# A change to a kernel

A Trainium2 kernel in Tile. Each change is traced through the code before it is run; then its result is given, and at the end why.

## The inputs

From the reference program:

~~~python
D_MODEL = 1024
BATCH = 1
SEQ = 256
DEPTH = 1
GRID_W = 64
CTX_LEN = 256
HEAD_DIM = 64
ROPE_THETA = 10000.0
NORM_EPS = 1e-6
F32 = jnp.float32
A_HEADS = 4
A_QK = HEAD_DIM
A_V = 2 * HEAD_DIM
A_QBLOCK = 128
B_HEADS = 4
B_DK = HEAD_DIM // 2
B_DV = HEAD_DIM
B_GATE_RANK = 16
B_GATE_TAU = 16.0
B_CHUNK = 64
C_HEADS = 4
C_DH = HEAD_DIM
NA_ROWS = 8
NA_COLS = 16
A_WIDTH = A_HEADS * A_V
B_WIDTH = B_HEADS * B_DV
C_WIDTH = C_HEADS * C_DH
MIX_WIDTH = A_WIDTH + B_WIDTH + C_WIDTH
IN_SIZES = (A_HEADS * 2 * A_QK, A_HEADS * 2 * A_QK, A_WIDTH,
            B_HEADS * B_DK, B_HEADS * B_DK, B_WIDTH, B_WIDTH, 2 * B_GATE_RANK,
            C_WIDTH, C_WIDTH, C_WIDTH)
IN_WIDTH = sum(IN_SIZES)
N_GROUPS = 4
EXPERTS_PER_GROUP = 8
N_EXPERTS = N_GROUPS * EXPERTS_PER_GROUP
TOP_K = 2
EXPERT_HIDDEN = 512
MOE_BLOCK = 128
DEPTH_2 = 2
CHUNK = 64
Q_BLOCK = 128
EPS = 1e-6
A_HEADS_2 = 8
A_NOPE = 64
A_ROPE = 32
A_VDIM = 64
A_QLORA = 256
A_KVLORA = 128
B_DIM = 64
POOL_CH = 64
def setup_inputs(seed=0):
    out = dict(first_inputs(seed))
    for name, value in second_inputs(seed + 1).items():
        if name != "x":
            out[name + "_2"] = value
    return out
def setup_inputs(seed=0):
    import zlib
    import numpy as np
    out = dict(_drawn_inputs(seed))
    spreads = {}
    factors = {'diff_sub_g': 3.909,
     'gla_b_decay': 3.305,
     'gla_norm_g': 5.83,
     'na_rel_bias': 50.343,
     'b_router_group': 7.248,
     'b_router_expert': 3.128,
     'q_norm_g_2': 3.09,
     'kv_norm_g_2': 3.105,
     'b_group_2': 8.0,
     'b_expert_2': 2.843,
     'final_g_2': 21.352,
     'pool_scale_2': 3.116}
    for name, (base, spread) in spreads.items():
        noise = np.random.default_rng([zlib.crc32(name.encode()), seed]).standard_normal(out[name].shape)
        drawn = base * np.exp(spread * noise) if base else spread * noise
        out[name] = jnp.asarray(drawn.astype(out[name].dtype))
    for name, factor in factors.items():
        out[name] = (out[name] * factor).astype(out[name].dtype)
    return out
~~~

## The kernel

This version passes the check below. Parts that the changes do not touch are left out, as marked.

~~~python
import math
from contextlib import ExitStack
import numpy as np
import concourse.bass as bass
import concourse.tile as tile
from concourse import mybir
from concourse._compat import with_exitstack
F32 = mybir.dt.float32
F32R = mybir.dt.float32r
I32 = mybir.dt.int32
AF = mybir.ActivationFunctionType
OP = mybir.AluOpType
# ... lines 13 to 31 left out
    def __init__(self, kind, first, n, at=0, spare=False):
        self.kind, self.first, self.n, self.at, self.spare = kind, first, n, at, spare
        self.width = 128 // n
def _plan(start, statics, wide, early, wides, pairs, late):
# ... lines 36 to 39 left out
    blocks = [Block("static", start + wide * i, wide) for i in range(lead)] + quads[:early]
    for r, halves in enumerate(wides):
        blocks += [Block("rank", r, 1, 128 * i) for i in range(halves)]
    blocks += [Block("rank", len(wides) + 2 * i, 2) for i in range(pairs)] + quads[early:]
    main = len(blocks)
    blocks += [Block("rank", len(cap) + 2 * i, 2, spare=True) for i in range(SPARE // 2)]
    return start, statics, lead, blocks, main, len(cap), cap
PLAN = {1: _plan(8, 4, 2, 3, (2, 1), 2, 2), 2: _plan(8, 8, 4, 0, (), 4, 4)}
def _layout_columns():
    sizes = [("qa", 512), ("ka", 512), ("va", 512), ("qb", 128), ("kb", 128), ("vb", 256), ("rb", 256),
             ("gb", 32), ("qn", 256), ("kn", 256), ("vn", 256)]
    cols, o = {}, 0
    for n, s in sizes:
        cols[n] = np.arange(o, o + s)
        o += s
    return cols
WIN_BLOCKS = ["kbqb", "vb", "rb", "ka0", "qa0", "ka1", "qa1", "va0", "va1", "kn", "qn", "vn"]
def _consts_main():
    i_ = np.arange(128)
    ident = np.eye(128)
# ... lines 60 to 77 left out
    return np.concatenate([ident, strict, iota1, rev8, pad], 1).astype(np.float32)
CM = {"ident": (0, 128), "strict": (128, 256), "iota1": (256, 512), "rev8": (512, 520), "key1": (520, 521),
# ... lines 80 to 82 left out
N_CM = 712
# ... lines 84 to 94 left out
    same = (u // 64) == (s // 64)
# ... lines 96 to 123 left out
    st = np.concatenate([s0, s1], 1)
# ... lines 125 to 135 left out
C2 = {"cos": (0, 256), "sin": (256, 512), "mla": (512, 896), "st": (896, 1280), "neg": (1280, 1664),
      "tri": (1664, 1792), "band": (1792, 1792 + 4 * 384)}
VEC = {}
def _vec_slots():
# ... lines 140 to 146 stand in the diff
N_VEC = _vec_slots()
def layout(inputs):
    g = {k: np.asarray(v) for k, v in inputs.items()}
    a = {}
# ... lines 151 to 155 left out
    bg = np.zeros((128, 2, 512), np.float32)
    bm = g["b_mod"][0].reshape(3, 4, 512)[1:]
    for i in range(4):
        bg[32 * i:32 * i + 2] = bm[None, :, i]
    a["bg"] = bg.reshape(128, 1024)
    cols = _layout_columns()
    order = {"kbqb": np.concatenate([cols["kb"], cols["qb"]]), "vb": cols["vb"], "rb": cols["rb"],
             "kn": cols["kn"], "qn": cols["qn"], "vn": cols["vn"]}
    for n in ("ka", "qa", "va"):
        order[n + "0"], order[n + "1"] = cols[n][:256], cols[n][256:]
    w = g["w_in"][0]
    a["win"] = np.stack([w[:, order[n]].reshape(8, 128, 256).transpose(1, 0, 2) for n in WIN_BLOCKS])
    wg = np.zeros((1024, 64), np.float32)
    wg[:, 0:16] = w[:, cols["gb"][:16]]
    wg[:, 32:48] = w[:, cols["gb"][16:]]
# ... lines 171 to 190 left out
    for l in range(2):
        w = g["w_in_2"][l]
        kr = np.tile(np.arange(384, 416), 4)
        blocks = [np.arange(0, 256), np.concatenate([np.arange(256, 384), kr])]
        blocks += [np.arange(416 + 256 * i, 416 + 256 * (i + 1)) for i in range(4)]
        win2.append(np.stack([w[:, b].reshape(8, 128, 256).transpose(1, 0, 2) for b in blocks]))
# ... lines 197 to 209 left out
    a["win2"], a["wuq2"], a["wsm2"] = np.stack(win2), np.stack(wuq2), np.stack(wsm2)
    a["wout2"] = g["w_out_2"].reshape(2, 2, 4, 128, 2, 512).transpose(0, 4, 1, 3, 2, 5).reshape(2, 4, 128, 4, 512)
    v = np.zeros((128, N_VEC), np.float32)
    def put(name, arr):
        o0, o1 = VEC[name]
        v[:arr.shape[0], o0:o1] = arr
    def col(vec):
        return vec.reshape(-1, 128).T
# ... lines 218 to 223 stand in the diff
    put("ggla", np.tile(g["gla_norm_g"][0], 2)[:, None])
    one = np.zeros((128, 1), np.float32)
    one[16] = one[48] = 1.0
    put("one", one)
    a["br"] = np.stack(br).reshape(1, 108)
    for l in range(2):
        put(f"n1g{l}", col(g["norm1_g_2"][l]))
        put(f"n2g{l}", col(g["norm2_g_2"][l]))
        put(f"qg{l}", col(g["q_norm_g_2"][l]))
        put(f"kvg{l}", col(g["kv_norm_g_2"][l]))
# ... lines 234 to 240 stand in the diff
    dc = np.clip(c[None, :] - c[:, None], -15, 15) + 15
    st = np.clip(c - 8, 0, 48)
    ok = (c[None, :] >= st[:, None]) & (c[None, :] < st[:, None] + 16)
    idx = np.where(ok, dr * 31 + dc, 15 * 31)
    rp = np.concatenate([g["na_rel_bias"][0].reshape(4, 15 * 31), np.full((4, 1), NEG, np.float32)], 1)
    a["bias"] = rp[:, idx].reshape(4, 2, 128, 256).transpose(2, 0, 1, 3)
    a["cm"], a["c1"], a["c2"] = _consts_main(), _consts_first(), _consts_second()
# ... lines 248 to 250 left out
class Stream:
    def __init__(self, nc, pool, slots, queue=None):
        self.nc, self.pool, self.free = nc, pool, list(slots)
        self.queue = queue or nc.sync
        self.specs, self.ready = [], []
        self.want, self.held = 0, []
        self.kinds = {}
    def unit(self, slot, dt=F32):
        u = Unit()
        u.slot = slot
        if self.kinds.get(slot, (None,))[0] != dt:
# ... lines 262 to 264 left out
    def add(self, src, dst=None):
        self.specs.append((src, dst))
    def pump(self):
        while self.specs:
            src, dst = self.specs[0]
            if dst is not None:
                self.queue.dma_start(dst, src)
                self.specs.pop(0)
                continue
            if not self.free:
                return
            if callable(src):
# ... lines 277 to 288 stand in the diff
    def reserve(self, n):
        self.want += n
    def borrow(self, dt=F32):
        return self.unit(self.held.pop(0), dt)
    def release(self, *units):
        for u in units:
            if self.want:
                self.want -= 1
                self.held.append(u.slot)
            else:
                self.free.append(u.slot)
        self.pump()
class K:
    pass
def _flat1(ap):
    n = len(ap.shape)
    ap = ap.rearrange("e p a b -> (e p) a b") if n == 4 else ap.rearrange("e p a -> (e p) a")
    return _flat(ap)
def _flat(ap):
    n = len(ap.shape)
# ... lines 309 to 313 left out
def hybrid_kernel(ctx: ExitStack, tc: tile.TileContext, A, out, dbg=None):
    nc = tc.nc
    pe, act, dve, pool = nc.tensor, nc.scalar, nc.vector, nc.gpsimd
    cons = ctx.enter_context(tc.tile_pool(name="cons", bufs=1))
    ringp = ctx.enter_context(tc.tile_pool(name="ringp", bufs=1))
    ctx.enter_context(tc.manual_schedule())
    def dump(name, ap):
        if dbg is not None and name in dbg:
            nc.gpsimd.dma_start(dbg[name], ap)
    def mark(label):
        if dbg is not None and "_mark" in dbg:
            dbg["_mark"](label)
    S = Stream(nc, ringp, range(RING - LENT - 1))
    lent = [S.unit(RING - LENT + i, F32R if i < 8 else F32) for i in range(LENT)]
    X = Unit()
    def take_x(u):
        X.u, X.t = u, u.t.rearrange("p (a d) -> p a d", a=2)
    take_x(S.unit(RING - LENT - 1))
    vecs = cons.tile([128, N_VEC], F32, name="vecs")
    cm = cons.tile([128, N_CM], F32, name="cm")
    S.add(A["vecs"], vecs)
    S.add(A["x"].rearrange("(a p) d -> p a d", p=128), X.t)
    S.add(A["cm"], cm)
    S.add(A["ctx"])
    S.add(_flat(A["wmod0"][0]))
    def stream_first(wgb, small):
        S.add(_flat(A["win"][0]))
        S.add(_flat(A["wgb"]), wgb)
        for u in range(1, 8):
            S.add(_flat(A["wmod0"][u]))
        for src, dst in small:
            S.add(src, dst)
        S.add(A["c1"])
        for b in range(1, 12):
            S.add(_flat(A["win"][b]))
            if 2 <= b < 10:
                S.add(A["wmod"][0, b - 2])
            if b == 9:
                S.add(A["bg"])
        S.add(_flat(A["bias"]))
        for u in range(8):
            S.add(A["wmod"][1, u])
        for u in range(4):
            S.add(_flat(A["wout"][u]))
    routes = {}
    def expert(R, u):
# ... lines 360 to 366 stand in the diff
        def get():
            if key not in routes:
                return None
            R = routes[key]
            ap = _flat1(src[bass.ds(expert(R, rank), 1)][(slice(None),) + sub])
            if rank < 2:
                return ap
            if "n" not in R.regs:
                nr = PLAN[key[0]][5]
                R.regs["n"] = nc.values_load(R.info[0:1, nr + SPARE + 1:nr + SPARE + 2], engines=[ENG.SP], min_val=0,
                                             max_val=32)
            return ap, R.regs["n"] > rank
        return get
    def add_moe(key, ups, dns, nu, nd):
        _, _, lead, blocks, NL, _, _ = PLAN[key[0]]
# ... lines 382 to 387 stand in the diff
        for p in range(NL + 1):
            if p < NL:
                add(p, ups, nu)
            if p > 0 and p != lead:
                add(p - 1, dns, nd)
            if p == lead - 1:
# ... lines 394 to 400 stand in the diff
                if b == 0:
                    S.add(A["c2"][:, 0:1792])
                if b == 1:
                    S.add(_flat(A["wuq2"][l]))
                    S.add(A["wsm2"][l])
            S.add(A["c2"][:, 1792:])
# ... lines 407 to 413 stand in the diff
        return cm[:, CM[n][0]:CM[n][1]]
    ident = cmc("ident")
    ones = cons.tile([128, 128], F32, name="ones")
    dve.memset(ones, 1.0)
# ... lines 418 to 432 left out
    def inv_root(wk, v, n, tag, tiles=None):
# ... lines 434 to 451 left out
    def transpose_cols(ps, src, dst, scale, bias, off):
        for dp in range(4):
            pt = bank(ps)
            for i in range(2):
                for a in range(2):
                    pe.transpose(pt[:, i * 256 + a * 128:i * 256 + (a + 1) * 128],
                                 src[:, a, (2 * dp + i) * 128:(2 * dp + i + 1) * 128], ident)
            for i in range(2):
# ... lines 460 to 462 left out
                if i == 0:
                    if bias is None:
                        act.activation(o, s, AF.Copy, scale=scale[:, dt:dt + 1])
                    else:
                        act.activation(o, s, AF.Identity, scale=scale[:, dt:dt + 1], bias=bias[:, dt:dt + 1])
                elif bias is None:
                    dve.tensor_scalar(o, s, scale[:, dt:dt + 1], None, op0=OP.mult)
                else:
                    dve.tensor_scalar(o, s, scale[:, dt:dt + 1], bias[:, dt:dt + 1], op0=OP.mult, op1=OP.add)
    TERMS = ((0, 0), (0, 1), (1, 0))
    def mm3(out, w, h, first, last, flip=False):
        for i, (pw, ph) in enumerate(TERMS):
# ... lines 475 to 477 left out
            pe.matmul(out, lhsT=a, rhs=b, start=first and i == 0, stop=last and i == 2, skip_group_check=True)
    def blk(t, a, hf):
        return t[:, a, hf * 512:(hf + 1) * 512]
    def inv_rms(wk, ss, n, shape, tag):
        r = wk.tile(shape, F32, name="rs" + tag)
        act.activation(r, ss, AF.Ln, scale=1.0 / n, bias=epst)
        act.activation(r, r, AF.Exp, scale=-0.5)
        return r
    BUFS = {"ps": 4, "tr": 2, "po": 2}
    def bank(ps, tag="ps"):
        return ps[tag].tile([128, 512], F32, name=tag, tag=tag, bufs=BUFS[tag])
    def banks(name):
# ... lines 490 to 493 left out
        E.ps = {"tr": low, "po": low, "ps": E.scores.enter_context(tc.tile_pool(name="psS" + name, bufs=1, space=PSUM))}
        return E
    def out_begin(ps, mixT, order):
        O = K()
        O.mixT, O.order, O.n = mixT, order, 0
        O.us = [S.take() for _ in range(4)]
        O.w = [u.t.rearrange("p (f c) -> p f c", f=4) for u in O.us]
        O.po = bank(ps, "tr")
# ... lines 502 to 507 left out
    def out_part(O, n):
        out_mm(O, O.po, 0, slice(0, 512), range(O.n, n))
# ... lines 510 to 529 left out
        R.mm = lambda: tag("mm", bufs=4 - R.nh)
# ... lines 531 to 668 left out
    def first_phase():
        with ExitStack() as es:
            wk = es.enter_context(tc.tile_pool(name="wkA", bufs=1))
# ... lines 672 to 679 left out
            lam = spareq[:, 256:384].rearrange("p (a b) -> p a b", a=2)
# ... lines 681 to 694 left out
            blocks = []
# ... lines 696 to 725 left out
            xn = b1.t.rearrange("p (a d) -> p a d", a=2)
# ... lines 727 to 765 left out
            def h_piece(dt):
                hf = wh.tile([128, 512], F32, name="hf", bufs=2)
                for i in range(2):
                    sl = slice(i * 256, (i + 1) * 256)
                    act.activation(hf[:, sl], xrs[dt // 4][:, dt % 4, sl], AF.Identity, scale=G1[:, dt, i:i + 1],
                                   bias=modT[:, 0, dt, i:i + 1])
# ... lines 772 to 1032 left out
            def g_step(i):
                for d in range(2):
# ... lines 1035 to 1041 left out
                    if i < 3:
                        last = 64 * j + (63 if d == 0 else 0)
# ... lines 1044 to 1080 left out
            bias = Unit()
# ... lines 1082 to 1226 left out
            last = proj_t(vnt, 0)
# ... lines 1228 to 1257 left out
    def moe_phase(kind, l, R, final=None):
        _, _, lead, blocks, NL, NR, _ = PLAN[kind]
        NS = NR + SPARE
        hid = 512 if kind == 1 else 256
        nf = hid // 128
        uw = 2 * hid
        nh = uw // 512
        key = (kind, l)
        with ExitStack() as es:
            wx = es.enter_context(tc.tile_pool(name=f"wkX{kind}{l}", bufs=1))
            wk = es.enter_context(tc.tile_pool(name=f"wkM{kind}{l}", bufs=1))
            es.callback(R.es.close)
            mm, y = R.mm, R.y
            mark("route")
            scale = G2 if kind == 1 else vec(f"n2g{l}")
            bias = None
            if kind == 1:
                bias = wx.tile([128, 8], F32, name="bias2")
# ... lines 1276 to 1286 left out
            def sel_p(g):
                P = wk.tile([128, 2, 256], F32R, name="P")
                i = 2 * g
                while i < min(2 * g + 2, len(blocks)):
                    blk, m = blocks[i], 1
# ... lines 1292 to 1373 left out
            def place_units():
# ... lines 1375 to 1377 left out
                for a in range(2):
                    pe.transpose(pu[0:32, 128 + a * 128:256 + a * 128], rpm[:, a], ident)
# ... lines 1380 to 1384 left out
                act.activation(R.rT, pu[0:32, 128:384], AF.Copy)
# ... lines 1386 to 1393 left out
            def gates():
                dg = wx.tile(s4, F32, name="dg")
                dve.tensor_sub(dg, lg, gm.to_broadcast(s4))
# ... lines 1397 to 1401 left out
                dve.reduce_sum(pg.rearrange("p a x o -> p a (x o)"), dg.rearrange("p a g o -> p a (g o)"), axis=AX.X)
                w1 = wx.tile(s4, F32, name="w1")
                dve.tensor_scalar(w1, e2, 1.0, None, op0=OP.add)
                dve.tensor_mul(w1, w1, pg.to_broadcast(s4))
# ... lines 1406 to 1408 left out
                dve.tensor_mul(o1, o1, w1.to_broadcast(s8))
                dve.tensor_mul(o2, o2, e2.to_broadcast(s8))
# ... lines 1411 to 1415 left out
                dve.tensor_copy(R.Gf[:, :, :, 0], cmc("tok").rearrange("p (a o) -> p a o", o=1).to_broadcast([128, 2, 32]))
            def publish():
                pq = mm()
# ... lines 1419 to 1421 left out
                routes[key] = R
                S.pump()
            def tables():
                pq = mm()
                for a in range(2):
# ... lines 1427 to 1430 left out
                    pe.transpose(pq[0:32, 256 + a * 128:384 + a * 128], R.Gd[:, a], ident)
# ... lines 1432 to 1434 left out
                act.activation(R.gT, pq[0:32, 256:512], AF.Copy)
            def unit_gates():
                pw = mm()
# ... lines 1438 to 1442 left out
                dve.tensor_copy(R.G[:, :, :, 0], cmc("tok").rearrange("p (a o) -> p a o", o=1).to_broadcast([128, 2, NS]))
            st = {}
            per = 2 if kind == 1 else 4
            def shared(p):
                return p < len(blocks) and blocks[p].at > 0
            class Ring:
# ... lines 1449 to 1451 left out
                def units(self, p, tag, n):
                    if shared(p):
                        return self.kept.pop(tag)
                    if (p, tag) == (lead - 1, "down") and self.S is S:
                        return self.kept.pop("ahead")
                    us = [self.S.take() for _ in range(n)]
                    if (p, tag) == (lead - 2, "down") and self.S is S:
                        self.kept["ahead"] = [self.S.take() for _ in range(n)]
# ... lines 1460 to 1462 left out
                def done(self, p, us):
                    if not shared(p + 1):
                        self.S.release(*us)
                def up(self, p, dt, hf):
                    if dt % per == 0 and hf == 0:
                        self.us = self.units(p, ("up", dt), blocks[p].n)
# ... lines 1469 to 1471 left out
                    if dt % per == per - 1:
                        self.done(p, self.us)
                def down(self, p, f, hf):
# ... lines 1475 to 1480 stand in the diff
                    self.done(p, self.ds)
            def reload(p, slots):
                sub = Stream(nc, ringp, slots, pool)
                sub.kinds = S.kinds
                first = blocks[p].first
                es = [nc.values_load(R.info[0:1, u:u + 1], engines=[ENG.Pool], min_val=0, max_val=31)
                      for u in (first, first + 1)]
                ups, dns = (A["up1"], A["dn1"]) if kind == 1 else (A["gu2"][l], A["dn2"][l])
                for src, n in ((ups, 8 // per), (dns, nf // 2)):
                    for i in range(n):
                        for e in es:
                            sub.add(_flat1(src[bass.ds(e, 1)][:, i]))
                sub.pump()
                return Ring(sub)
            def pair_mm(out, x_of, ws, start, stop):
                w = 128 // len(ws)
                for e, wt in enumerate(ws):
                    pe.matmul(out[w * e:w * e + w], lhsT=x_of(w * e, w * e + w), rhs=wt, start=start, stop=stop)
            def up(p, src, hooks=()):
# ... lines 1500 to 1503 left out
                for h in hooks.get(-1, ()):
                    h()
                for dt in range(8):
                    for hf in range(nh):
                        pair_mm(pu[:, hf * 512:(hf + 1) * 512], lambda a, b: xg[:, dt, c + a:c + b], src.up(p, dt, hf),
                                dt == 0, dt == 7)
                    src.up_done(p, dt)
                    for h in hooks.get(dt, ()):
# ... lines 1512 to 1517 left out
            def tr(p):
                s = st[p]
                pt = mm()
                for f in range(nf):
                    pe.transpose(pt[:, f * 128:(f + 1) * 128], s.hd[:, f * 128:(f + 1) * 128], ident)
                s.hT = wk.tile([128, nf, 128], F32, name="hdT")
                act.activation(s.hT.rearrange("p f s -> p (f s)"), pt[:, 0:hid], AF.Copy)
                gt = grp[p // 2][1]
                s.gt, s.sm = gt[:, p % 2, 1:2], wk.tile([128, 256], F32R, name="sm", bufs=2)
                dve.tensor_scalar(s.sm, iota, gt[:, p % 2, 0:1], None, op0=OP.is_equal)
            def split_y(p, hf, pd):
                s = st[p]
                end = p == NL - 1 and hf == 1
                yh = wk.tile([128, 512], F32R, name="P" if end else "yh")
                yl = wk.tile([128, 512], F32R, name="xg" if end else "yl")
                if kind == 1:
                    dve.scalar_tensor_tensor(pd, pd, s.gt, gmod[:, hf * 512:(hf + 1) * 512], op0=OP.mult, op1=OP.mult)
                    act.activation(yh, pd, AF.Copy)
                    dve.tensor_sub(yl, pd, yh.bitcast(F32))
                else:
# ... lines 1538 to 1559 stand in the diff
                    for i in range(2):
                        pe.matmul(y[2 * a + hf], lhsT=s.sm[:, a * 128:(a + 1) * 128], rhs=s.y[hf][i], start=False,
                                  stop=True, skip_group_check=True)
            def spare(p, nun):
                if p == len(blocks):
                    return
                with tc.If(nun > 2 * (p - NL)):
# ... lines 1567 to 1570 left out
                    hT = area[:, 1024:1024 + hid].rearrange("p (f s) -> p f s", f=nf)
# ... lines 1572 to 1576 left out
                    pg = mm()
                    c0 = 128 * b
                    for e in range(2):
                        for a in range(2):
                            c = c0 + 64 * e
                            pe.matmul(pg[64 * e:64 * e + 64, 0:2], lhsT=P.bitcast(F32)[:, a, c:c + 64],
                                      rhs=R.G[:, a, blocks[p].first + e], start=(a == 0), stop=(a == 1))
# ... lines 1584 to 1588 left out
                    for dt in range(8):
                        for hf in range(nh):
                            pair_mm(pu[:, hf * 512:(hf + 1) * 512], lambda u, v: xg[:, dt, c0 + u:c0 + v],
# ... lines 1592 to 1595 left out
                    pt = mm()
                    for f in range(nf):
                        pe.transpose(pt[:, f * 128:(f + 1) * 128], hd[:, f * 128:(f + 1) * 128], ident)
                    act.activation(hT.rearrange("p f s -> p (f s)"), pt[:, 0:hid], AF.Copy)
                    for hf in range(2):
                        pd = mm()
                        for f in range(nf):
                            pair_mm(pd, lambda u, v: hT[:, f, u:v], src.down(p, f, hf), f == 0, f == nf - 1)
                        if kind == 1:
                            dve.scalar_tensor_tensor(yt, pd, gt[:, 1:2], gmod[:, hf * 512:(hf + 1) * 512],
                                                     op0=OP.mult, op1=OP.mult)
                        else:
                            dve.tensor_scalar(yt, pd, gt[:, 1:2], None, op0=OP.mult)
                        for a in range(2):
                            pe.matmul(y[2 * a + hf], lhsT=smw[:, a * 128:(a + 1) * 128], rhs=yt, start=False,
                                      stop=True, skip_group_check=True)
# ... lines 1612 to 1617 stand in the diff
                               3: [gates, first[3]], 5: [tables], 7: [unit_gates]}
            else:
                first_hooks = {-1: [first[0], rank_experts, first[1]], 1: [place_units], 3: [publish, first[2]],
                               4: [gates, first[3]], 6: [tables], 7: [unit_gates]}
            ring_src = Ring(S)
            ng = (NL + 1) // 2
            ALL = [(0, 0), (1, 0), (0, 1), (1, 1)]
            for p in range(NL + 1):
                g = p // 2
                if p == NL - 2:
# ... lines 1628 to 1637 stand in the diff
                if p == 0:
                    up(p, ring_src, first_hooks)
                    sel_p(1)
                    sel_g(0)
                else:
                    up(p, ring_src)
                for z in range(2):
# ... lines 1645 to 1647 left out
                    if p >= 2 and z == 0:
                        scat(p - 2, ALL[2:])
                if p % 2 == 1 and g + 1 < ng:
                    sel_g(g + 1)
# ... lines 1652 to 1665 stand in the diff
            junk = {}
            def square(a, i, hf, on_act):
                x, o = y[2 * a + hf] if i == 0 else blk(X.t, a, hf), ss[:, a, i, hf:hf + 1]
                if on_act not in junk:
                    junk[on_act] = mm()
                if on_act:
                    act.activation(junk[on_act], x, AF.Square, scale=1.0 / 32, accum_out=o)
# ... lines 1673 to 1678 stand in the diff
                    dve.tensor_mul(blk(X.t, a, hf), y[2 * a + hf], fgu.t[:, hf * 512:(hf + 1) * 512])
            square(0, 0, 0, True)
            keep(1, 0)
            square(1, 0, 0, True)
# ... lines 1683 to 1691 left out
                square(1, 1, 1, False)
            dve.scalar_tensor_tensor(v[:, :, 0:1], ss[:, :, 0, 0:1], EPS, ss[:, :, 0, 1:2], op0=OP.add, op1=OP.add)
            if nv == 2:
                dve.tensor_add(v[:, :, 1:2], ss[:, :, 1, 0:1], ss[:, :, 1, 1:2])
# ... lines 1696 to 1703 stand in the diff
            if final == 1:
                xn = R.lu.t.rearrange("p (a d) -> p a d", a=2)
                for a, hf in ((0, 0), (0, 1), (1, 0), (1, 1)):
# ... lines 1707 to 1714 stand in the diff
        with ExitStack() as es:
            wk = es.enter_context(tc.tile_pool(name=f"wkB{l}", bufs=1))
            E = banks(f"B{l}")
            ps = E.ps
# ... lines 1719 to 1723 left out
            hl = S.borrow(F32R)
            sets = [[S.borrow(F32R) for _ in range(2)] for _ in range(2)]
            hT = [u.t.rearrange("p (k t) -> p k t", k=8) for u in (hu, hl)]
            ready = []
            def prep():
# ... lines 1729 to 1732 left out
                u = S.take()
                hi, lo = (v.t for v in sets[n % 2])
                halves = [slice(q * 1024, (q + 1) * 1024) for q in range(2)]
                for sl in halves:
                    act.activation(hi[:, sl], u.t[:, sl], AF.Copy)
                def low():
                    for sl in halves:
                        dve.tensor_sub(lo[:, sl], u.t[:, sl], hi[:, sl])
                    S.release(u)
# ... lines 1742 to 1746 left out
            S.reserve(5)
            low = prep()
            c2u = S.take()
            for a in range(2):
                dve.tensor_scalar(dg[:, a], ident, R.vrt[a][-1], None, op0=OP.mult)
            g1 = vec(f"n1g{l}")
            for dp in range(4):
                pt = bank(ps)
                for i in range(2):
                    for a in range(2):
                        pe.matmul(pt[:, i * 256 + a * 128:i * 256 + (a + 1) * 128],
                                  lhsT=X.t[:, a, (2 * dp + i) * 128:(2 * dp + i + 1) * 128], rhs=dg[:, a], start=True,
                                  stop=True)
                dts = [(dt, pt[:, i * 256:(i + 1) * 256]) for i, dt in enumerate((2 * dp, 2 * dp + 1))]
                for dt, v in dts:
                    act.activation(hT[0][:, dt], v, AF.Copy, scale=g1[:, dt:dt + 1])
                for dt, v in dts:
                    dve.scalar_tensor_tensor(hT[1][:, dt], v, g1[:, dt:dt + 1], hT[0][:, dt], op0=OP.mult,
                                             op1=OP.subtract)
            low()
            if l == 0:
                for a in range(2):
                    pool.tensor_scalar(X.t[:, a], X.t[:, a], R.vrt[a][0], None, op0=OP.mult)
            mark("inprojB")
            def block():
# ... lines 1772 to 1774 left out
                if prep.n == 2:
                    hold.uq, hold.usm = S.take(), S.take()
                return w
            def proj_d():
                w = block()
                p = bank(ps)
                for i, (pw, ph) in enumerate(TERMS):
                    for f in range(2):
                        for dt in range(8):
                            pe.matmul(p[:, f * 256:(f + 1) * 256], lhsT=w[pw][:, dt, f * 128:(f + 1) * 128],
                                      rhs=hT[ph][:, dt], start=(i == 0 and f == 0 and dt == 0),
                                      stop=(i == 2 and dt == 7), skip_group_check=True)
                return p
            def proj_t(st, a):
                if a == 0:
                    st.w, st.p = block(), bank(ps)
                for dt in range(8):
                    mm3(st.p[:, a * 256:(a + 1) * 256], lambda z: st.w[z][:, dt],
                        lambda z: hT[z][:, dt, a * 128:(a + 1) * 128], dt == 0, dt == 7, flip=True)
# ... lines 1794 to 1801 left out
            xu = S.borrow()
# ... lines 1803 to 1805 left out
            ku = S.borrow()
            qT, kT = (u.t.rearrange("p (h t) -> p h t", h=8) for u in (lu, ku))
            act.activation(sq[:, 512:768], pkv[:, 0:256], AF.Square)
            act.activation(krw[:, 0], pkv[:, 256:512], AF.Copy)
            pss = bank(ps, "tr")
# ... lines 1811 to 1903 left out
            def mla_item(h):
# ... lines 1905 to 1910 left out
                def soft():
# ... lines 1912 to 1915 left out
                    for i, sl in enumerate((slice(0, 256), slice(256, 384))):
                        dve.reduce_max(nm[:, i:i + 1], e[:, sl], axis=AX.X, negate=True)
                        act.activation(e[:, sl], e[:, sl], AF.Exp, bias=nm[:, i:i + 1], accum_out=sm[:, i:i + 1])
# ... lines 1919 to 1923 left out
                def fin():
                    p = bank(ps, "tr")
                    for i, c in enumerate((256, 0, 128)):
                        pe.transpose(p[:, i * 128:(i + 1) * 128], t.e[:, c:c + 128], ident)
                    pT = wk.tile([128, 384], F32, name="pT", bufs=2)
                    act.activation(pT, p[:, 0:384], AF.Copy)
# ... lines 1930 to 1932 left out
            def stick_item(h):
                t = Unit()
                hp = h // 2
                def score():
                    if h % 2 == 0:
                        hold.p = [bank(ps), bank(ps)]
                        for k0, n0, c0, n in ((0, 0, 0, 256), (128, 128, 256, 128)):
                            for m in range(2):
                                hs = slice(64 * m, 64 * m + 64)
# ... lines 1942 to 1944 left out
                def soft():
# ... lines 1946 to 1951 left out
                    act.activation(sp, sp, AF.Ln, bias=1.0)
                def soft2():
                    dve.scalar_tensor_tensor(t.sp, t.zm, 0.0, t.sp, op0=OP.max, op1=OP.add)
                def fin():
                    sp, zm = t.sp, t.zm
                    pc = bank(ps, "tr")
# ... lines 1958 to 1968 left out
            def pool_part(gp):
                p = bank(ps, "tr")
                for z, (c0, n) in enumerate(((0, 256), (256, 128))):
# ... lines 1972 to 1976 left out
                act.activation(dT, p[:, 0:256], AF.Copy)
                def second():
                    p = bank(ps, "tr")
                    pe.matmul(p[:, 0:256], lhsT=wsm[:, gp * 128:(gp + 1) * 128], rhs=dT, start=True, stop=True)
                    act.activation(mixT[:, 6 + gp], p[:, 0:256], AF.Copy, scale=vec(f"ps{l}")[:, gp:gp + 1])
                later.append(second)
            vst, ust = Unit(), Unit()
            def do_v(a):
                p = proj_t(vst, a)
                act.activation(vbt[:, a], p[:, a * 256:(a + 1) * 256], AF.Copy)
            def do_u(a):
                p = proj_t(ust, a)
                dve.tensor_copy(ut[:, a], p[:, a * 256:(a + 1) * 256])
                if a == 1:
                    bandu.u = S.take()
                    S.release(hu, hl, *sets[0], *sets[1])
# ... lines 1993 to 2003 left out
            S.reserve(2)
            S.release(ku, c2u, bandu.u, au, bu)
            mark("outprojB")
            dump(f"mixT2{l}", mixT)
            def finish(a, sl, po):
                dve.tensor_add(X.t[:, a, sl], X.t[:, a, sl], po)
            return out_route(2, hold.O, E, finish, wrk, brow[:, 1 + l], lu.t, lu.t, ([mu], [lu]))
    R = first_phase()
    R = moe_phase(1, 0, R, 0)
    for l in range(2):
# ... lines 2014 to 2020 stand in the diff
    from concourse.bass_utils import run_bass_kernel_spmd as _run
    a = layout(inputs)
    nc = _bacc.Bacc("TRN2", target_bir_lowering=False, num_devices=1, dynamic_dma_scratch_size=SCRATCH)
    arrays, args = {}, {}
    for name in _NAMES:
        arrays[f"in_{name}_dram"] = a[name]
        args[name] = nc.dram_tensor(f"in_{name}_dram", a[name].shape, F32, kind="ExternalInput").ap()
# ... lines 2028 to 2032 left out
~~~

## The check

Each version is built for the chip and then run in the instruction-level simulator with its race detector on. The run must end, and the outputs must be finite and agree with the reference within bounds. A version can fail by a data race, a semaphore race, a deadlock, NaN or inf, wrong values, a read of memory that it has not written, or a refusal by the build. The simulator fills memory that was never written with NaN and refuses most reads of bytes that still belong to an earlier tile. Tile gives a tile its slot at its first write; tiles of one tag take their slots in the order in which the code first writes them, while other ready work may be reordered; a deadlock over slots is found when the kernel is built.

## Change 1, to the kernel above

~~~diff
--- before.py
+++ after.py
@@ -140,7 +140,7 @@
     o = 0
     for n, s in [("c", 16), ("bmod", 48), ("g1", 8), ("g2", 8), ("gsub", 1), ("ggla", 1), ("one", 1),
                  ("n1g0", 8), ("n1g1", 8), ("n2g0", 8), ("n2g1", 8), ("qg0", 2), ("qg1", 2), ("kvg0", 1),
-                 ("kvg1", 1), ("ps0", 2), ("ps1", 2)]:
+                 ("kvg1", 1), ("ps0", 2), ("ps1", 2), ("fg0", 8), ("fg1", 8)]:
         VEC[n] = (o, o + s)
         o += s
     return o
@@ -218,6 +218,8 @@
     cc = np.stack([g["c"].reshape(8, 128), g["c_ctx"].reshape(8, 128)], -1)
     put("c", cc.transpose(1, 0, 2).reshape(128, 16))
     put("bmod", col(g["b_mod"][0]))
+    put("fg0", col(g["final_g"]))
+    put("fg1", col(g["final_g_2"]))
     put("g1", col(g["norm1_g"][0]))
     put("g2", col(g["norm2_g"][0]))
     put("gsub", col(g["diff_sub_g"][0]))
@@ -234,7 +236,6 @@
         put(f"ps{l}", col(g["pool_scale_2"][l]))
     a["vecs"] = v
     a["lam"] = g["diff_lambda"][0].reshape(1, 256)
-    a["fg"] = np.stack([g["final_g"], g["final_g_2"]])[:, None, :]
     t = np.arange(256)
     r, c = t // 64, t % 64
     dr = r[None, :] - r[:, None] + 7
@@ -277,12 +278,16 @@
                 src = src()
                 if src is None:
                     return
-            cond = None
-            if isinstance(src, tuple):
-                src, cond = src
             self.specs.pop(0)
             u = self.unit(self.free.pop(0))
-            self.queue.dma_start(u.t[:, :src.shape[1]], src, **({} if cond is None else {"cond": cond}))
+            parts = src if isinstance(src, list) else [src]
+            for j, part in enumerate(parts):
+                ap, cond = part if isinstance(part, tuple) else (part, None)
+                if len(parts) == 1:
+                    to = u.t[:, :ap.shape[1]]
+                else:
+                    to = u.t.rearrange("p (e f c) -> p e f c", e=2, f=2)[:, j]
+                self.queue.dma_start(to, ap, **({} if cond is None else {"cond": cond}))
             self.ready.append(u)
     def take(self):
         return self.ready.pop(0)
@@ -360,7 +365,17 @@
         if u not in R.regs:
             R.regs[u] = nc.values_load(R.info[0:1, u:u + 1], engines=[ENG.SP], min_val=0, max_val=31)
         return R.regs[u]
-    def piece(key, src, blk, i, sub):
+    def piece(key, src, blk, i, sub, half=None):
+        if half is not None:
+            one, two = (piece(key, src, blk, i + j, sub) for j in range(2))
+            cols = slice(512 * half, 512 * half + 512)
+            def get2():
+                got = [one(), two()]
+                if got[0] is None:
+                    return None
+                got = [g if isinstance(g, tuple) else (g, None) for g in got]
+                return [(ap.rearrange("p (f c) -> p f c", f=2)[:, :, cols], cond) for ap, cond in got]
+            return get2
         if blk.kind == "static":
             return _flat(src[blk.first + i][sub])
         rank = blk.first + i
@@ -382,6 +397,12 @@
         def add(p, src, n):
             if blocks[p].at:
                 return
+            if p >= NL - 2 and src is dns:
+                for hf in range(2):
+                    for i in range(n):
+                        for e in (0, 2):
+                            S.add(piece(key, src, blocks[p], e, (i,), hf))
+                return
             for i in range(n):
                 for e in range(blocks[p].n):
                     S.add(piece(key, src, blocks[p], e, (i,)))
@@ -394,7 +415,6 @@
                 add(p, dns, nd)
     def stream_rest():
         add_moe((1, 0), A["up1"], A["dn1"], 4, 2)
-        S.add(A["fg"][0].to_broadcast([128, 1024]))
         for l in range(2):
             for b in range(6):
                 S.add(_flat(A["win2"][l, b]))
@@ -407,7 +427,6 @@
             for u in range(4):
                 S.add(_flat(A["wout2"][l, u]))
             add_moe((2, l), A["gu2"][l], A["dn2"][l], 2, 1)
-        S.add(A["fg"][1].to_broadcast([128, 1024]))
     def vec(n):
         return vecs[:, VEC[n][0]:VEC[n][1]]
     def cmc(n):
@@ -1475,6 +1494,10 @@
                     n = blocks[p].n
                     if f == 0 and hf == 0:
                         self.ds = self.units(p, "down", n * (nf // 2))
+                    if NL - 2 <= p < NL:
+                        k = (hf * (nf // 2) + f // 2) * 2
+                        return [self.ds[k + e // 2].t.rearrange("p (e f c) -> p e f c", e=2, f=2)[:, e % 2, f % 2]
+                                for e in range(4)]
                     return [u.t.rearrange("p (k c) -> p k c", k=2)[:, f % 2, hf * 512:(hf + 1) * 512]
                             for u in self.ds[f // 2 * n:f // 2 * n + n]]
                 def down_done(self, p):
@@ -1538,22 +1561,21 @@
                     act.activation(yh, pd, AF.Copy, scale=s.gt)
                     dve.scalar_tensor_tensor(yl, pd, s.gt, yh.bitcast(F32), op0=OP.mult, op1=OP.subtract)
                 s.y[hf] = (yh, yl)
+            def down_half(p, src, hf, mid=None):
+                s = st[p]
+                if hf == 0:
+                    s.y = {}
+                pd = mm()
+                for f in range(nf):
+                    pair_mm(pd, lambda a, b: s.hT[:, f, a:b], src.down(p, f, hf), f == 0, f == nf - 1)
+                    if f == mid:
+                        scat(p, ALL[0:2])
+                split_y(p, hf, pd)
+                if hf == 1:
+                    src.down_done(p)
             def down(p, src):
-                s = st[p]
-                s.y, pds = {}, {}
-                last = p == NL - 1
-                m = 2 if last else nf
-                for z in range(0, nf, m):
-                    for hf in range(2):
-                        if z == 0:
-                            pds[hf] = mm()
-                        for f in range(z, z + m):
-                            pair_mm(pds[hf], lambda a, b: s.hT[:, f, a:b], src.down(p, f, hf), f == 0, f == nf - 1)
-                            if hf == 1 and f == (nf - 1 if last else nf // 2):
-                                scat(p, ALL[0:2])
-                        if z + m == nf:
-                            split_y(p, hf, pds[hf])
-                src.down_done(p)
+                down_half(p, src, 0)
+                down_half(p, src, 1, nf // 2)
             def scat(p, blocks):
                 s = st[p]
                 for a, hf in blocks:
@@ -1612,6 +1634,19 @@
                     src.down_done(p)
                     act.preload_act_table_set("natural_log_exp_and_others")
                     spare(p + 1, nun)
+            fgs = {}
+            def final_row():
+                if final is None:
+                    return
+                fgs[0] = S.borrow()
+                col = vec(f"fg{final}")
+                for hf in range(2):
+                    pf = mm()
+                    for k in range(4):
+                        pe.matmul(pf[:, k * 128:(k + 1) * 128],
+                                  lhsT=col[:, 4 * hf + k:4 * hf + k + 1].to_broadcast([128, 128]), rhs=ident, start=True,
+                                  stop=True)
+                    act.activation(fgs[0].t[:, hf * 512:(hf + 1) * 512], pf, AF.Copy)
             first = [lambda dp=dp: gather(0, dp) for dp in range(4)]
             if kind == 1:
                 first_hooks = {-1: [first[0], rank_experts, first[1]], 0: [place_units], 1: [publish, first[2]],
@@ -1628,10 +1663,12 @@
                     nun = nc.values_load(R.info[0:1, NS:NS + 1], engines=[ENG.PE, ENG.Activation, ENG.DVE, ENG.Pool],
                                          min_val=0, max_val=SPARE)
                 if p == NL - 1:
-                    S.reserve(5 if final == 1 else 6)
+                    S.reserve({0: 7, 1: 6}.get(final, 6))
                 if p == NL:
+                    down_half(p - 1, ring_src, 0)
                     scat(p - 2, ALL[2:])
-                    down(p - 1, ring_src)
+                    down_half(p - 1, ring_src, 1)
+                    scat(p - 1, ALL[0:2])
                     break
                 if p > 0 and p % 2 == 0 and g + 1 < ng:
                     sel_p(g + 1)
@@ -1652,14 +1689,19 @@
                 if p == NL - 1:
                     act.preload_act_table_set("natural_log_exp_and_others")
                     spare(NL, nun)
+                    final_row()
+                    down_half(p - 1, ring_src, 0)
+                    down_half(p - 1, ring_src, 1)
+                    tr(p)
+                    scat(p - 1, ALL[0:2])
+                    continue
                 if p > 0:
                     down(p - 1, ring_src)
                 tr(p)
             scat(NL - 1, ALL[2:])
             mark("moe_end")
             take_x(S.borrow())
-            if final is not None:
-                fgu = S.take()
+            fgu = fgs.get(0)
             nv = 2 if final == 0 else 1
             ss = wx.tile([128, 2, nv, 2], F32, name="ssf")
             v, r, t = (cons.tile([128, 2, nv], F32, name=f"f{c}{nv}") for c in "vrt")
@@ -1673,6 +1715,8 @@
                 else:
                     dve.scalar_tensor_tensor(junk[on_act], x, 1.0 / 1024, x, op0=OP.mult, op1=OP.mult, accum_out=o)
             def keep(a, hf):
+                if final == 1 and hf == 1:
+                    return
                 if final is None:
                     dve.tensor_copy(blk(X.t, a, hf), y[2 * a + hf])
                 else:
@@ -1696,8 +1740,6 @@
                 dve.scalar_tensor_tensor(v[:, :, 1:2], v[:, :, 0:1], EPS, v[:, :, 1:2], op0=OP.mult, op1=OP.add)
             inv_root(wx, v, 2 * nv, "", (r, t))
             vrt = [[r[:, a, i:i + 1] for i in range(nv)] for a in range(2)]
-            if final is not None:
-                S.release(fgu)
             mark("final")
             R.lu = S.unit(R.lu.slot)
             R.vrt = vrt
@@ -1707,8 +1749,11 @@
                     if hf == 0:
                         act.activation(blk(xn, a, hf), blk(X.t, a, hf), AF.Copy, scale=vrt[a][0])
                     else:
-                        dve.tensor_scalar(blk(xn, a, hf), blk(X.t, a, hf), vrt[a][0], None, op0=OP.mult)
+                        dve.scalar_tensor_tensor(blk(xn, a, hf), y[2 * a + hf], vrt[a][0], fgu.t[:, 512:1024], op0=OP.mult,
+                                                 op1=OP.mult)
                         nc.sync.dma_start(out[a * 128:(a + 1) * 128], xn[:, a])
+            if final is not None:
+                S.release(fgu)
             return R
     def second_phase(l, R):
         hu, lu = R.hu, R.lu
@@ -2014,7 +2059,7 @@
         R = second_phase(l, R)
         R = moe_phase(2, l, R, 1 if l == 1 else None)
 _NAMES = ["x", "ctx", "wmod", "wmod0", "win", "wgb", "wdec", "wout", "up1", "dn1", "gu2", "dn2", "wr1", "br", "win2", "wuq2", "wsm2",
-          "wout2", "vecs", "lam", "bg", "fg", "bias", "cm", "c1", "c2"]
+          "wout2", "vecs", "lam", "bg", "bias", "cm", "c1", "c2"]
 def kernel(**inputs):
     import concourse.bacc as _bacc
     import concourse.tile as _tile
~~~

### Trace

1. Hunks in order.
- `_vec_slots`: adds `fg0`, `fg1`, 8 columns each (64 bytes per partition in `vecs`).
- `layout`: fills both, drops `a["fg"]`.
- `pump`: a source may be a list of parts, each going to a quarter-pair view of one unit.
- `piece`: a `half` form joining two experts' 512-column halves.
- `add_moe`: the last two blocks' down weights stream by half.
- `stream_rest`: both `fg` loads go.
- `Ring.down`: new indexing for `NL-2 <= p < NL`.
- `down` is split into `down_half`; `scat` moves for the last two blocks.
- `final_row`: builds the gain row by PE into an `mm` bank, then a borrowed unit.
- Reserve: 7, 6 or 6.
- `keep` skips `hf == 1` for `final == 1`; the output reads `y` directly; the release of `fgu` is later.
- `_NAMES` loses `fg`.

2. Names. `A["fg"]` had two readers, both removed, and its take `fgu = S.take()` is removed too, so stream and take counts still match. `VEC` is filled by the same loop that returns `N_VEC`, so the array and tile widths agree. The 64 extra bytes are small growth, and no total can be formed.

3. Geometry of the split units. A unit has 2048 columns by `"p (k c) -> p k c", k=2` with c = 1024. Each part is `[128, 2, 512]` after `[:, :, cols]`. The destination `"p (e f c)", e=2, f=2` at `[:, j]` is `[128, 2, 512]` as well. Two parts cover all 2048 columns.

4. Order of the split units. Kind 1 has nf = 4: 2 halves x 2 `i` x 2 pairs = 8 units, and `units` takes `n * (nf // 2)` = 8 if n = 4. The reader's k for hf=0, f=0 is 0; hf=0, f=3 is 2; hf=1, f=3 is 6, plus `e // 2`. That is the order added. Kind 2 has nf = 2: 4 units, k = 0 for hf=0 and 2 for hf=1. The lines that build `quads` are left out; n = 4 is taken from the pairs (0, 2) and the range(4).

5. Could the streamed order differ from the taken order? Adds run ups(NL-2), dns(NL-3), ups(NL-1), dns(NL-2), dns(NL-1). Consumption runs up(NL-1), both halves of NL-2, then both halves of NL-1. They match. Spare blocks have p >= NL and keep the old layout, matching `reload`.

6. Conditional parts. Each part keeps its own `cond`. A skipped part leaves the unit's older bytes, as a skipped whole unit did earlier; the granularity changes to half a unit. `got[0] is None` covers both experts, because both look up the same route key.

7. `final_row` values. `lhsT[p, m] = col[p]` for every m and `rhs = ident`, so out[m, n] = col[n]. `col()` puts vec[j*128+p] at column j, and 4*hf+k selects the right 128 values. Four matmuls with `start=True` share a bank on disjoint columns; the Trainium skill's PSUM page says such a start clears bits and not data, and nothing accumulates here. The output is 512 fp32, one bank. Both operands are fp32 in SBUF, and the step-0 columns are a plain element step.

8. Who supplies its unit? `reserve` at p = NL-1 precedes `up(NL-1)`, which releases at least 8 units (kind 2: two groups of four). Held therefore reaches 6 or 7 before `final_row` borrows. For final 0, 7 = gain + X + `hl` + four in `sets`. For None, 6 = those without the gain. For 1, gain + X fit within 6. The slots that `spare` uses are left out, but the held count there does not shrink.

9. The moved `scat`. `yh` and `yl` come from `wk` with `bufs=1`. In the earlier code `scat(p, ALL[0:2])` preceded `split_y(p, 1)`. Now, for NL-2, `split_y(.., 1)` is written before `tr(p)` and `scat(p - 1, ALL[0:2])`, which still reads the first `yh`. Does the second `yh` wait for ever?

10. By engine: ACT stops at the write of the second `yh`, DVE at `yl`. PE has the hf=1 down matmuls, four transposes in `tr`, then the scatter. With kind 1, `nh` = 2, so `mm` has 2 banks if `R.nh` follows it: pd0, pd1, then `pt` on pd0's bank. That bank is freed by `split_y(.., 0)`, which waits on nothing blocked. The scatter needs `sm` of NL-2, written one trip earlier, and the first `yh`/`yl`. PE gets there, the slot frees, ACT goes on to the `hdT` copy. No cycle.

11. The last trip: `down_half(NL-1, 0)` needs hT (ACT, after the second `yh`) and pd1's bank, both released by step 10. Its `split_y` writes the third `yh`, waiting for `scat(p - 2, ALL[2:])`, which is next on PE with inputs ready. Then hf=1 uses pt's bank, free after the ACT copy, and the tags `P` and `xg`. `scat(NL-1, ALL[0:2])` follows, and `ALL[2:]` after the loop. Every wait points at work that PE can reach. What remains is whether `manual_schedule` hands out slots in strict text order, in which case the build would report a slot deadlock; the printed lines do not show it.

12. Accumulation into `y` keeps `start=False`; each of the four (a, hf) regions still gets each block once. Reordering alters only rounding.

13. Final output. For `final == 1`, hf=1: `y * vrt * fg[512:1024]` equals the earlier (y*fg)*vrt. The instruction has one PSUM tensor, one SBUF tensor and a [P,1] scalar, legal on VectorE. `square(.., i=0)` reads `y`; `square` reads X's hf=1 half only for nv = 2, which is final 0, where `keep` still writes it. `y` lives until `R.es.close` on leaving the block. Releasing `fgu` later covers this read.

14. Weighing: shapes, stream order, unit counts and values close. The riskiest access is the second `yh` written ahead of the first one's scatter in the text; it closes because `scat(p - 1, ALL[0:2])` sits on PE behind nothing blocked. The forecast is a pass, with a slot deadlock at build as the main alternative.

Verdict before the run: it passes the check (chance of passing: 63 in 100).

### Result

The version passed the check. It also gave the right result on a Trainium2 chip.

## Why change 1 passed

A near version deadlocked:

~~~text
DeadlockException: Deadlock detected!
Tile hdT_5451 (needed by I-5452, InstActivation from kernel.py::1547) is waiting for a slot of tag 'hdT' (without tag= or offset=, a tile's tag is its name) of pool 'wkM10' (bufs=1); all of that tag's slots are held by hdT_4111.
Tile mm_5461 (needed by I-5462, InstMatmult from kernel.py::1646) is waiting for a slot of tag 'mm' (without tag= or offset=, a tile's tag is its name) of pool 'psMA' (bufs=2); all of that tag's slots are held by mm_5446, mm_5455.
If the tiles on a line above must be live at the same time, raise bufs= for their tag or give some of them another tag.
  line 2074, in kernel: with _tile.TileContext(nc) as tc:
~~~

From that version to this one:

~~~diff
--- before.py
+++ after.py
@@ -1690,8 +1690,8 @@
                     act.preload_act_table_set("natural_log_exp_and_others")
                     spare(NL, nun)
-                    tr(p)
                     final_row()
                     down_half(p - 1, ring_src, 0)
                     down_half(p - 1, ring_src, 1)
+                    tr(p)
                     scat(p - 1, ALL[0:2])
                     continue
~~~

The easiest place to break is the last trip before `p == NL`, where PE must read one block's `hdT` before ACT writes the next. `tr` makes `s.hT` from tag `hdT` in a pool with `bufs=1`, and `down_half(p - 1, ...)` reads the older one. The passing order puts `tr(p)` after both `down_half(p - 1, ring_src, ...)` calls, so the matmuls that free the slot stand ahead of it on PE.

The near version put `tr(p)` before `final_row()`. Its message says that the activation I-5452 waits for an `hdT` slot held by hdT_4111, and that mm_5461, needed by a matmul, finds both `mm` slots of `psMA` held by mm_5446 and mm_5455. Likely mm_5446 is `pt` of `tr`, mm_5455 the first `pf`, and mm_5461 the second. The copy out of the first `pf` stands behind the blocked `hdT` copy on ACT. PE stops at the second `pf`, before the `down_half` matmuls that would release hdT_4111, which closes the cycle.

The rule is in the message and the code: one `hdT` slot and two `mm` slots, each kept until its last reader. In the passing order `final_row` runs with no `pt` pending, so its banks drain.

The trace in hindsight. Steps 10 and 11 decided it: they walk the engines through the `yh` slot and the two `mm` banks and find no cycle. That closes a real slot risk, but not the one the near version met: no step asks who holds the single `hdT` slot when `tr(p)` writes it, nor sets the two `pf` banks of `final_row` beside `pt`. Step 4 rested on n = 4 from left-out `quads` lines, and step 10 on `R.nh`; the message's `bufs=2` confirms two banks for `mm` in `psMA`. The pass settles step 11's doubt for this kernel: the build accepts a second `yh` written in the text ahead of the scatter that frees the first.

To carry over. When a producer such as `tr(p)` or a user of the same bank tag such as `final_row` is moved around the reader of a `bufs=1` tile, check for each tag that the instructions releasing the old slot precede, on their own engine, anything that waits on the new tile's writer.
